# A change to a kernel

A Trainium2 kernel in Tile. Each change is traced through the code before it is run; then its result is given, and at the end why.

## The inputs

From the reference program:

~~~python
D_MODEL = 1024
BATCH = 1
SEQ = 256
DEPTH = 2
CHUNK = 64
HEAD_DIM = 64
N_HEADS = D_MODEL // HEAD_DIM
DECAY_LORA = 64
AAA_LORA = 64
GATE_LORA = 128
GN_EPS = 64e-5
RMS_EPS = 1e-6
Q_BLOCK = 128
D_FF = 3584
N_EXPERTS = 8
TOP_K = 2
MOE_ROW_BLOCK = 256
N_A = (DEPTH + 1) // 2
N_B = DEPTH // 2
kernel_name = 'hybrid_rwkv7_fox_moe_trunk'
_drawn_inputs = setup_inputs
def setup_inputs(seed: int = 0) -> dict:
    key = jax.random.key(seed)
    ks = iter(jax.random.split(key, 40))
    f32 = jnp.float32
    D, H, N, F, E = D_MODEL, N_HEADS, HEAD_DIM, D_FF, N_EXPERTS
    nrm = lambda shape, s: jax.random.normal(next(ks), shape, f32) * s
    uni = lambda shape, lo, hi: jax.random.uniform(next(ks), shape, f32, lo, hi)
    return {
        'x': nrm((BATCH, SEQ, D), 1.0),
        'norm_g': 1.0 + nrm((DEPTH, 2, D), 0.02),
        'final_g': 1.0 + nrm((D,), 0.02),
        'rwkv_mu': uni((N_A, 6, D), 0.0, 1.0),
        'rwkv_w_rkv': nrm((N_A, 3, D, D), D ** -0.5),
        'rwkv_w0': uni((N_A, D), -5.0, 1.0),
        'rwkv_w1': nrm((N_A, D, DECAY_LORA), D ** -0.5),
        'rwkv_w2': nrm((N_A, DECAY_LORA, D), 0.5 * DECAY_LORA ** -0.5),
        'rwkv_a0': nrm((N_A, D), 0.1),
        'rwkv_a1': nrm((N_A, D, AAA_LORA), D ** -0.5),
        'rwkv_a2': nrm((N_A, AAA_LORA, D), 0.5 * AAA_LORA ** -0.5),
        'rwkv_g1': nrm((N_A, D, GATE_LORA), D ** -0.5),
        'rwkv_g2': nrm((N_A, GATE_LORA, D), GATE_LORA ** -0.5),
        'rwkv_k_k': 0.85 + nrm((N_A, D), 0.02),
        'rwkv_k_a': 1.0 + nrm((N_A, D), 0.02),
        'rwkv_r_k': nrm((N_A, H, N), 0.1),
        'rwkv_gn_g': 1.0 + nrm((N_A, D), 0.02),
        'rwkv_gn_b': nrm((N_A, D), 0.02),
        'rwkv_w_o': nrm((N_A, D, D), D ** -0.5),
        'fox_w_in': nrm((N_B, D, 4 * D + H), D ** -0.5),
        'fox_b_f': uni((N_B, H), 1.0, 4.0),
        'fox_q_gain': 1.0 + nrm((N_B, N), 0.02),
        'fox_k_gain': 1.0 + nrm((N_B, N), 0.02),
        'fox_w_o': nrm((N_B, D, D), D ** -0.5),
        'ffn_w_gu': nrm((N_A, D, 2 * F), D ** -0.5),
        'ffn_w_down': nrm((N_A, F, D), F ** -0.5),
        'moe_w_router': nrm((N_B, D, E), D ** -0.5),
        'moe_w_gu': nrm((N_B, E, D, 2 * F), D ** -0.5),
        'moe_w_down': nrm((N_B, E, F, D), F ** -0.5),
    }
def setup_inputs(seed=0):
    import zlib
    import numpy as np
    out = dict(_drawn_inputs(seed))
    spreads = {}
    factors = {'final_g': 2.779,
     'rwkv_k_k': 3.128,
     'rwkv_gn_b': 3.929,
     'fox_q_gain': 8.0,
     'fox_k_gain': 4.17}
    for name, (base, spread) in spreads.items():
        noise = np.random.default_rng([zlib.crc32(name.encode()), seed]).standard_normal(out[name].shape)
        drawn = base * np.exp(spread * noise) if base else spread * noise
        out[name] = __import__('jax').numpy.asarray(drawn.astype(out[name].dtype))
    for name, factor in factors.items():
        out[name] = (out[name] * factor).astype(out[name].dtype)
    return out
~~~

## The kernel

This version passes the check below. Parts that the changes do not touch are left out, as marked.

~~~python
import math
from contextlib import ExitStack
import numpy as np
import concourse.bass as bass
import concourse.tile as tile
from concourse import mybir
from concourse._compat import with_exitstack
F32 = mybir.dt.float32
F32R = mybir.dt.float32r
I32 = mybir.dt.int32
AF = mybir.ActivationFunctionType
ALU = mybir.AluOpType
# ... lines 13 to 15 left out
D = 1024
# ... lines 17 to 20 left out
E = 8
KB = D // 128
# ... lines 23 to 38 left out
    after={'v': 'r'},
# ... lines 40 to 56 left out
for _n, _w in (("ident", 128), ("tri_in", 128), ("tri_ex", 128), ("gmask", 128), ("cind", 2), ("odd16", 1),
# ... lines 58 to 64 left out
def make_consts():
# ... lines 66 to 71 left out
    same = (p // 64) == (j // 64)
    put("ident", p == j)
# ... lines 74 to 91 left out
def tile_trunk(ctx: ExitStack, tc: tile.TileContext, x, norm_g, final_g, mu, w_rkv, w0, w1, w2, a0, a1, a2,
               g1, g2, k_k, k_a, r_k, gn_g, gn_b, w_o, f_w_in, f_bf, f_qg, f_kg, f_wo, ff_gu, ff_dn,
               m_wr, m_gu, m_dn, cst, out, stages=("rwkv", "ffn", "fox", "moe", "fin")):
    nc = tc.nc
    cpool = ctx.enter_context(tc.tile_pool(name="cpool", bufs=1))
    spool = ctx.enter_context(tc.tile_pool(name="spool", bufs=2))
    psum = ctx.enter_context(tc.tile_pool(name="psum", bufs=8, space=PSUM))
    dpool = ctx.enter_context(tc.tile_pool(name="dpool", bufs=1, space=DRAM))
    def ps(name="ps"):
        return psum.tile([128, 512], F32, name=name, tag="ps")
    res = [cpool.tile([128, D], F32, name=f"res{t}") for t in range(2)]
    nc.sync.dma_start(res[0], x[0, 0:128, :])
# ... lines 104 to 108 left out
    def cc(n, lo=0, hi=None, parts=slice(0, 128)):
        a, b = _C[n]
        for rng, t in ctile.items():
            if rng[0] <= a and b <= rng[1]:
                return t[parts, a - rng[0] + lo:(b if hi is None else a + hi) - rng[0]]
        raise KeyError(n)
    nc.sync.dma_start(res[1], x[0, 128:256, :])
    load_consts(cpool, C_RWKV)
    ident = cc("ident")
# ... lines 118 to 121 left out
    NV = 12
    vstack = ExitStack()
    vstack.enter_context(tc.using_default_side("right"))
    vrow = vstack.enter_context(tc.tile_pool(name="vrowp", bufs=1)).tile([NV, D], F32, name="vrow")
# ... lines 126 to 129 left out
    vt = cpool.tile([128, KB, NV], F32, name="vt")
    pv = ps("pv")
    for k in range(KB):
        nc.tensor.transpose(pv[:, k * NV:(k + 1) * NV], vrow[:, k * 128:(k + 1) * 128], ident[:NV, :NV])
    nc.vector.tensor_copy(vt, pv[:, :KB * NV].rearrange("p (k v) -> p k v", v=NV))
    vstack.close()
    def vcol(row, k):
        return vt[:, k, row:row + 1]
    kpn = lambda w: w.rearrange("(k p) n -> p k n", p=128)
    class Weights:
# ... lines 140 to 144 left out
        def load(self):
            while self.free and self.nd < len(self.specs):
# ... lines 147 to 150 left out
                self.raw.append((t, pool))
# ... lines 152 to 161 left out
        def split_next(self):
# ... lines 163 to 165 left out
            self.out.append(hl)
            self.nsp += 1
            if pool is not self.once:
                self.free.append(pool)
# ... lines 170 to 177 left out
        nc.scalar.copy(hi, src)
        nc.vector.tensor_tensor(lo, src, hi.bitcast(F32), ALU.subtract)
    def mm3(o, lh, ll, rh, rl, first, last):
        nc.tensor.matmul(o, lh, rh, start=first, stop=False)
        nc.tensor.matmul(o, lh, rl, start=False, stop=False)
        nc.tensor.matmul(o, ll, rh, start=False, stop=last)
    def mm3s(o, wh, wl, xh, xl, first, last):
        nc.tensor.matmul(o, wh, xh, start=first, stop=False)
        nc.tensor.matmul(o, wh, xl, start=False, stop=False)
        nc.tensor.matmul(o, wl, xh, start=False, stop=last)
    def rms_stats(t):
        ss = spool.tile([128, 2], F32, name="ss", tag="ss", bufs=4)
        for i in range(2):
            nc.scalar.activation(ps("junk"), res[t][:, i * 512:(i + 1) * 512], AF.Square, accum_out=ss[:, i:i + 1])
        rs = spool.tile([128, 1], F32, name="rs", tag="rs", bufs=4)
        nc.vector.tensor_scalar(rs, ss[:, 1:2], 1.0 / D, RMS_EPS, ALU.mult, ALU.add)
        nc.scalar.activation(rs, ss[:, 0:1], AF.Sqrt, bias=rs, scale=1.0 / D)
        nc.vector.reciprocal(rs, rs)
        return rs
    def rms_T(uT, grow, t):
        n = KB // len(uT)
        rs = rms_stats(t)
        for hf in range(2):
            xn = spool.tile([128, 512], F32, name="xn", tag="xn")
            nc.scalar.activation(xn, res[t][:, hf * 512:(hf + 1) * 512], AF.Copy, scale=rs)
            p = ps("ptr")
            for j in range(4):
                nc.tensor.transpose(p[:, j * 128:(j + 1) * 128], xn[:, j * 128:(j + 1) * 128], ident)
            for i in range(4 // n):
                k = hf * 4 + i * n
                nc.vector.tensor_tensor(
                    uT[k // n][:, :, t * 128:(t + 1) * 128],
                    p[:, i * n * 128:(i + 1) * n * 128].rearrange("p (j t) -> p j t", t=128),
                    vt[:, k:k + n, grow:grow + 1].to_broadcast([128, n, 128]), ALU.mult)
    class Norm:
        def __init__(self, grow, u32, uh=None, ul=None):
            self.grow, self.u32, self.uh, self.ul = grow, u32, uh, ul
            self.rs, self.ss, self.late = [None] * 2, {}, []
# ... lines 216 to 223 stand in the diff
            rs, ss = self.rs[t], self.ss[t]
            nc.vector.tensor_scalar(rs, ss[:, 1:2], 1.0 / D, RMS_EPS, ALU.mult, ALU.add)
            nc.scalar.activation(rs, ss[:, 0:1], AF.Sqrt, bias=rs, scale=1.0 / D)
            nc.vector.reciprocal(rs, rs)
        def rows(self, t, hf):
            ts = slice(t * 128, (t + 1) * 128)
            p = ps("ptr")
            for j in range(4):
                k = hf * 4 + j
                nc.tensor.transpose(p[:, j * 128:(j + 1) * 128], res[t][:, k * 128:(k + 1) * 128], ident)
            u = self.u32[hf][:, :, ts]
            nc.vector.tensor_tensor(u, p.rearrange("p (j t) -> p j t", t=128),
                                    vt[:, hf * 4:hf * 4 + 4, self.grow:self.grow + 1].to_broadcast([128, 4, 128]),
                                    ALU.mult)
            if self.uh is not None:
                split(u, self.uh[hf][:, :, ts], self.ul[hf][:, :, ts])
        def added(self, t, hf):
            self.flush()
            self.late.append((t, hf))
        def flush(self):
            for t, hf in self.late:
                with tc.high_priority(offset=AHEAD):
                    self.rows(t, hf)
                    self.stat(t, hf)
                    if hf == 1:
                        self.scale(t)
            self.late = []
        def all(self):
            for t in range(2):
                for hf in range(2):
                    self.added(t, hf)
            self.flush()
        def across(self, pool):
            p = ps("prs")
            for t in range(2):
                nc.tensor.matmul(p[:, t * 128:(t + 1) * 128], self.rs[t].to_broadcast([128, 128]), ident,
                                 start=True, stop=True)
            rsb = pool.tile([128, T], F32, name="rsb")
# ... lines 262 to 266 left out
    def add_res(t, nh, p):
        cs = slice(nh * 512, (nh + 1) * 512)
        with tc.high_priority(offset=AHEAD):
            nc.vector.tensor_tensor(res[t][:, cs], res[t][:, cs], p, ALU.add)
    def out_proj_part(pw, W, k0, a, lhs, norm=None):
        ws = [W.get() for _ in range(2)]
        for t in range(2):
            for nh in range(2):
# ... lines 275 to 277 left out
                if k0 + a == KB:
                    add_res(t, nh, pw[t][nh])
                    norm.added(t, nh)
# ... lines 281 to 287 left out
    def ffn_specs():
        sp = []
        for c in range(7):
            for gu in range(2):
                for kh in range(2):
                    n0 = gu * F + c * 512
                    sp.append((kpn(ff_gu[0])[:, kh * 4:kh * 4 + 4, n0:n0 + 512], (4, 512)))
        return sp + [(dn_view(ff_dn[0])[c], (2, D)) for c in range(14)]
    def fox_specs():
# ... lines 297 to 299 left out
        for c in range(4):
            n0 = 3 * D + c * 256
            sp.append((kpn(f_w_in[0])[:, :, n0:n0 + 256], (8, 256)))
        return sp + op_specs(f_wo[0], 4)
    CH = [(0, 1024), (1024, 1024), (2048, 1024), (3072, 512)]
    def expert_specs(wg, wd):
        sp = []
        for n0, w in CH:
            a = 2048 // w
            for gu in range(2):
                for i in range(KB // a):
                    sp.append((kpn(wg)[:, i * a:(i + 1) * a, gu * F + n0:gu * F + n0 + w], (a, w)))
        dn = dn_view(wd)
        return sp + [(dn[c], (2, D)) for c in range(14)]
    def rwkv():
        es = ExitStack()
        qpool = es.enter_context(tc.tile_pool(name="rq", bufs=8))
        xpool = es.enter_context(tc.tile_pool(name="rx", bufs=2))
        mpool = es.enter_context(tc.tile_pool(name="rm", bufs=2))
        wsp = es.enter_context(tc.tile_pool(name="rws", bufs=OPT["sb"]))
        upool = es.enter_context(tc.tile_pool(name="ru", bufs=OPT["nu"]))
        lpool = es.enter_context(tc.tile_pool(name="rl", bufs=2))
        wraw = es.enter_context(tc.tile_pool(name="rwr", bufs=4))
        U2 = lambda shape, name, dt=F32: upool.tile(shape, dt, name=name, tag="u")
        h3 = lambda a: a.rearrange("p (h d) -> p h d", d=HD)
        half = lambda c: slice(64 * (c % 2), 64 * (c % 2) + 64)
# ... lines 326 to 332 left out
        def free(n, kind):
            stock[kind].extend([now[0]] * n)
# ... lines 335 to 338 left out
        def weave(parts):
# ... lines 340 to 353 left out
            while live:
                best = None
                for it in list(live):
                    while it[3] is not None and it[3][0] in "WBUQ":
# ... lines 358 to 370 left out
                    if it[3] is None:
# ... lines 372 to 381 left out
                    if best is None or t < best[0] - OPT["slack"]:
                        best = t, it
                if best is None:
                    assert it[3] is None, ["no part can go on", {k: len(v) for k, v in stock.items()},
# ... lines 386 to 395 left out
                else:
                    end = t + (pe_cost(t, cost, 1.0 if weight is None else weight) if eng == "P" else cost)
# ... lines 398 to 408 left out
        hw = lpool.tile([65, T], F32, name="hw", bufs=1)
        ha = lpool.tile([65, T], F32, name="ha", bufs=1)
        hg = lpool.tile([128, T], F32, name="hg", bufs=1)
        nc.gpsimd.memset(hw[64:65, :], 1.0)
        nc.gpsimd.memset(ha[64:65, :], 1.0)
        def lora_w(parts, name):
            w = qpool.tile([128, KB, 128], F32, name=name, tag="Q")
            wm = qpool.tile([128, KB, 128], F32, name=name + "m", tag="Q")
            for src, n, c0, m in parts:
                nc.scalar.dma_start(w[:, :, c0:c0 + m], kpn(src))
                nc.vector.tensor_tensor(wm[:, :, c0:c0 + m], w[:, :, c0:c0 + m],
                                        vt[:, :, 4 + n:5 + n].to_broadcast([128, KB, m]), ALU.mult)
# ... lines 421 to 432 left out
        def lora_wa():
            yield "B", 1
            p = []
            yield from lora1(lwa, p.append)
# ... lines 437 to 443 left out
        def lora_g():
# ... lines 445 to 447 left out
            yield from lora1(lg, p.append)
# ... lines 449 to 512 left out
        def weights():
            ns = []
            for i, key in enumerate(wkey):
# ... lines 516 to 522 left out
                ns.append(i)
# ... lines 524 to 532 left out
        def mm(o, x, w, first, last):
            if w[1] is None:
# ... lines 535 to 539 left out
        def project():
            for n, (key, nh) in enumerate(OPT["proj"]):
                yield "B", 2
                pp = [ps("pp") for _ in range(2)]
                for i in range(4):
                    yield "W", ("w", n * 4 + i), ("x", key, i)
                    x = xs[key, i]
                    for t in range(2):
                        yield "P", 1.72 if x[1] is None else 1.3
                        for j in range(2):
                            sl = (slice(None), j, slice(t * 128, t * 128 + 128))
                            mm(pp[t], [None if a is None else a[sl] for a in x],
                               [None if a is None else a[:, j, :] for a in wts[n * 4 + i]],
# ... lines 553 to 556 left out
                    if last(2, "x", key, i) and (key != "k" or i % 2 == 1):
                        free(1 if x[1] is None else 2, "Q" if key == "k" else "U")
# ... lines 559 to 580 left out
        def bonus(nh, t):
# ... lines 582 to 584 left out
            nc.gpsimd.tensor_tensor(h3(v), h3(v), bsum[nh, t][:, :, None].to_broadcast([128, 8, HD]), ALU.mult)
# ... lines 586 to 591 left out
        def decay_w(nh):
# ... lines 593 to 595 left out
            cs = slice(nh * 512, (nh + 1) * 512)
            w2s, a2s = U2([65, 512], "w2s"), U2([65, 512], "a2s")
            yield "D", (0.4, 0.05, 0.4, 0.05, 0.73, 0.73, 0.73)
            nc.scalar.dma_start(w2s[0:64, :], w2[0][:, cs])
            nc.scalar.dma_start(w2s[64:65, :], w0[:, cs])
            nc.scalar.dma_start(a2s[0:64, :], a2[0][:, cs])
            nc.scalar.dma_start(a2s[64:65, :], a0[:, cs])
# ... lines 603 to 606 left out
            Mab[nh] = mpool.tile([64, 4, 8, 64], F32, name="Mab")
            nhc[nh] = w2s, a2s, kkb, kab, rkb
            mark("dw", nh)
        def operands(nh, t):
# ... lines 611 to 613 left out
            ts = slice(t * 128, (t + 1) * 128)
# ... lines 615 to 649 left out
            nc.scalar.activation(sq, kk, AF.Square)
# ... lines 651 to 664 left out
            nc.vector.tensor_tensor(h3(kk), h3(kk), rn[:, :, None].to_broadcast([128, 8, HD]), ALU.mult)
# ... lines 666 to 696 left out
            bsum[nh, t] = lpool.tile([128, 8], F32, name="bs", tag=f"bs{nh}{t}", bufs=1)
# ... lines 698 to 700 left out
        def transposed(nh, t, src, o):
# ... lines 702 to 704 left out
            for j in range(4):
                js = slice(j * 128, (j + 1) * 128)
                nc.tensor.transpose(pa[:, js], src[:, js], ident)
# ... lines 708 to 713 left out
        def bkt(nh, t):
            yield "W", ("BK", nh, t)
            for c in (2 * t, 2 * t + 1):
# ... lines 717 to 719 left out
                for j in range(4):
                    js = slice(j * 128, (j + 1) * 128)
                    nc.tensor.transpose(pb[:, js], BK[nh, c][:, js], ident)
# ... lines 723 to 729 left out
        def grams(nh, t):
            for c in (2 * t, 2 * t + 1):
# ... lines 732 to 734 left out
                for par in range(2):
# ... lines 736 to 743 left out
                    h4 = slice(par * 4, par * 4 + 4)
                    for r0, t0, t1, dst in ((0, 0, 64, Mab[nh][:, c, h4, :]), (0, 64, 128, Mrb[nh, c][:, h4, :]),
                                            (64, 0, 128, q[64:128, :, c % 2, :])):
                        yield "V", cost_v(4 * (t1 - t0))
                        mk = cc("gmask", t0, t1, parts=slice(r0, r0 + 64))
                        nc.vector.tensor_tensor(dst, pg3[r0:r0 + 64, :, t0:t1],
                                                mk[:, None, :].to_broadcast([64, 4, t1 - t0]), ALU.mult)
# ... lines 751 to 753 left out
        def solve(nh):
# ... lines 755 to 757 left out
            rows = lambda b: slice(32 * b, 32 * b + 32)
# ... lines 759 to 767 left out
            pr = [slice(0, 64), slice(64, 128)]
# ... lines 769 to 774 left out
            for s in range(1, 31):
                n, w = (s + 1) // 2, 31 - s
                yield "V", 0.25 + 2 * n * w / 960
                tm = lpool.tile([128, 128], F32, name="tm", tag="tm", bufs=2)
                tm = tm[:, 0:n * w].rearrange("p (a b) -> p a b", b=w)
                nc.vector.tensor_tensor(tm, W[:, 0:n, s:s + 1].to_broadcast([128, n, w]),
                                        U[:, s:s + 1, s + 1:32].to_broadcast([128, n, w]), ALU.mult)
# ... lines 782 to 797 left out
            for hf in range(2):
                hq = slice(16 * hf, 16 * hf + 16)
# ... lines 800 to 808 left out
                for j in range(16):
                    nc.tensor.matmul(pB[0:32, j * 32:(j + 1) * 32], m2[rows(0), 16 * hf + j, rows(1)], x11[:, j, :],
# ... lines 811 to 814 left out
                for j in range(16):
                    nc.tensor.matmul(pW[0:32, j * 32:(j + 1) * 32], bsb[:, j, :], w22[:, 16 * hf + j, :],
# ... lines 817 to 821 left out
                for c in (2 * hf, 2 * hf + 1):
                    mark("solve", nh, c)
        def chain(nh, par):
            g3 = lambda a: h3(a)[:, par:8:2, :]
            yield "W", ("v", nh)
            for c in range(4):
# ... lines 828 to 837 left out
                PCb = PC[nh][:, par:8:2, c:c + 1].to_broadcast([64, 4, 64])
# ... lines 839 to 844 left out
                if c < 3:
                    yield "G", cost_g(256), "i"
                    sp = lpool.tile([64, 4, 64], F32, name="sp", tag="sp", bufs=3)
                    nc.gpsimd.tensor_tensor(sp, g3(v)[0:64], PCb, ALU.mult)
                yield "A", cost_a(256)
                rh = lpool.tile([64, 256], F32, name="rh", tag="rh", bufs=3)
# ... lines 851 to 858 left out
                if c < 3:
# ... lines 860 to 866 left out
                    tmp = lpool.tile([64, 4, 64], F32, name="st", tag="st", bufs=2)
# ... lines 868 to 880 left out
        def gates(nh):
# ... lines 882 to 902 left out
        def finish(nh, t):
            yield "W", ("chain", nh, 0, 2 * t + 1), ("chain", nh, 1, 2 * t + 1), ("gate", nh), ("bonus", nh, t)
            y = yt[nh, t]
            yield "U", 4
            st = lpool.tile([128, 16], F32, name="gst", tag="gst", bufs=3)
            mean, rstd = st[:, 0:8], st[:, 8:16]
            yield "V", 2 * cost_v(512) + 0.07
            nc.vector.tensor_reduce(mean, h3(y), AX.X, ALU.add)
            nc.vector.tensor_scalar(mean, mean, 1.0 / HD, None, ALU.mult)
            nc.vector.tensor_tensor(h3(y), h3(y), mean[:, :, None].to_broadcast([128, 8, HD]), ALU.subtract)
            yield "A", cost_a(512)
            sq = U2([128, 512], "ysq")
            nc.scalar.activation(sq, y, AF.Square)
            yield "V", cost_v(512), "i"
            nc.vector.tensor_tensor(y, y, gnb[nh], ALU.mult)
            yield "V", cost_v(512)
            nc.vector.tensor_reduce(rstd, h3(sq), AX.X, ALU.add)
            yield "A", 0.2, "q"
            nc.scalar.activation(rstd, rstd, AF.Sqrt, bias=epsr[:, 0:1], scale=1.0 / HD)
            yield "V", 0.07 + 2 * cost_v(512)
            nc.vector.reciprocal(rstd, rstd)
            nc.vector.tensor_tensor(h3(y), h3(y), rstd[:, :, None].to_broadcast([128, 8, HD]), ALU.mult)
            nc.vector.tensor_tensor(y, y, vsb[nh, t], ALU.add)
            yield "B", 1
            yield "P", 0.44
            p = ps("pz")
            ts = slice(t * 128, (t + 1) * 128)
            for j in range(4):
                nc.tensor.transpose(p[:, j * 128:(j + 1) * 128], y[:, j * 128:(j + 1) * 128], ident)
            yield "V", 0.85
            z = U2([128, 4, 128], "z")
            for j in range(4):
                nc.vector.scalar_tensor_tensor(z[:, j, :], p[:, j * 128:(j + 1) * 128], vcol(10, nh * 4 + j),
                                               gT[nh, j // 2][:, j % 2, ts], ALU.add, ALU.mult)
            free(1, "B")
            zh[nh, t] = U2([128, 4, 128], f"zh{nh}{t}", F32R)
            zl[nh, t] = U2([128, 4, 128], f"zl{nh}{t}", F32R)
            yield "A", cost_a(512)
            nc.scalar.copy(zh[nh, t], z)
            yield "V", cost_v(512)
            nc.vector.tensor_tensor(zl[nh, t], z, zh[nh, t].bitcast(F32), ALU.subtract)
            free(6 if last(2, "fin", nh) else 4, "U")
            mark("fin", nh, t)
        def outp():
            pw = None
            n = len(wkey) - 8
            for i in range(0, 8, 2):
                if i % 4 == 0:
                    yield "W", ("fin", i // 4, 0), ("fin", i // 4, 1)
                if pw is None:
# ... lines 953 to 972 left out
        parts = dict(c00=chain(0, 0), c01=chain(0, 1), c10=chain(1, 0), c11=chain(1, 1), s0=solve(0), s1=solve(1),
                     d=diff(), h=lora_wa(), hg=lora_g(), xk=mixed("k", 1), xr=mixed("r", 0), xv=mixed("v", 2),
                     w=weights(), L=loads(), F=project(), ev=evacuate(), O=outp(),
                     g0=gates(0), g1=gates(1), D0=decay_w(0), D1=decay_w(1))
        for nh in range(2):
            for t in range(2):
                parts.update({f"o{nh}{t}": operands(nh, t), f"b{nh}{t}": bkt(nh, t), f"m{nh}{t}": grams(nh, t),
                              f"f{nh}{t}": finish(nh, t), f"v{nh}{t}": bonus(nh, t)})
# ... lines 981 to 984 left out
    def ffn(W, npool, next_norm):
        es = ExitStack()
        pool = es.enter_context(tc.tile_pool(name="ff", bufs=1, reuse_waits="tile"))
        W.split_ahead()
        norm = Norm(1, *norm_tiles(npool))
        norm.all()
        uh, ul = norm.uh, norm.ul
        rot = es.enter_context(tc.tile_pool(name="ffr", bufs=2, reuse_waits="tile"))
# ... lines 993 to 995 left out
        for c in range(7):
            pgu = [[ps("pgu") for _ in range(2)] for _ in range(2)]
            for gu in range(2):
                ws = [W.get() for _ in range(2)]
                for t in range(2):
                    ts = slice(t * 128, (t + 1) * 128)
# ... lines 1002 to 1009 left out
            for t in range(2):
                sg = spool.tile([128, 512], F32, name="sg", tag="xn")
                nc.scalar.activation(sg, pgu[0][t], AF.Silu, scale=norm.rs[t])
                hm = rot.tile([128, 512], F32, name="hm")
                nc.vector.scalar_tensor_tensor(hm, pgu[1][t], norm.rs[t], sg, ALU.mult, ALU.mult)
                def transposes(c=c, t=t, hm=hm):
                    p = ps("pht")
                    for j in range(4):
                        nc.tensor.transpose(p[:, j * 128:(j + 1) * 128], hm[:, j * 128:(j + 1) * 128], ident)
                    ts = slice(t * 128, (t + 1) * 128)
                    split(p.rearrange("p (j t) -> p j t", j=4), hh[c][:, :, ts], hl[c][:, :, ts])
                late.append(transposes)
        acc = [[ps("acc") for _ in range(2)] for _ in range(2)]
        norm2 = next_norm()
        for cs_ in [[c] for c in range(12)] + [[12, 13]]:
            ws = {c: W.get() for c in cs_}
            for t in range(2):
                ts = slice(t * 128, (t + 1) * 128)
                for nh in range(2):
                    ns = slice(nh * 512, (nh + 1) * 512)
# ... lines 1030 to 1043 left out
    def fox(W, npool, norm, norm2):
        es = ExitStack()
        pool = es.enter_context(tc.tile_pool(name="fx", bufs=1, reuse_waits="tile"))
        rot = es.enter_context(tc.tile_pool(name="fxr", bufs=2, reuse_waits="tile"))
# ... lines 1048 to 1052 left out
        gains = pool.tile([64, 2], F32, name="gains")
        nc.gpsimd.dma_start(gains[:, 0:1], f_qg.rearrange("o d -> d o"))
        nc.gpsimd.dma_start(gains[:, 1:2], f_kg.rearrange("o d -> d o"))
        nc.gpsimd.tensor_scalar(gains[:, 0:1], gains[:, 0:1], HD ** -0.5, None, ALU.mult)
        u32, uh, ul = norm.u32, norm.uh, norm.ul
        rs = norm.rs
# ... lines 1059 to 1062 left out
        def forget():
            for t in range(2):
# ... lines 1065 to 1070 left out
                nc.vector.scalar_tensor_tensor(z, p[:, 0:H], rs[t], bfb, ALU.mult, ALU.add)
# ... lines 1072 to 1086 left out
        def tokmajor(sink):
            pp = [ps("pp") for _ in range(2)]
            ws = [W.get() for _ in range(2)]
            for t in range(2):
                ts = slice(t * 128, (t + 1) * 128)
# ... lines 1092 to 1096 left out
        def qk_norm(t, pp):
            sq = ps("sq")
            nc.scalar.activation(sq, pp, AF.Square, scale=rs[t])
# ... lines 1100 to 1103 left out
            nc.vector.tensor_scalar(rq, rq, rs[t], None, ALU.mult)
            qn = rot.tile([128, 512], F32, name="qn", tag="qn", bufs=4)
            nc.vector.tensor_tensor(h3(qn), h3(pp), rq[:, :, None].to_broadcast([128, 8, HD]), ALU.mult)
            return qn
        def qk_T(dst, gi, nh, qns):
            for t in range(2):
                p = ps("pqt")
                for j in range(4):
                    nc.tensor.transpose(p[:, j * 128:(j + 1) * 128], qns[t][:, j * 128:(j + 1) * 128], ident)
                for par in range(2):
                    h0 = nh * 8 + par
                    nc.scalar.activation(dst[0:64, h0:h0 + 7:2, t * 128:(t + 1) * 128],
                                         p[par * 64:par * 64 + 64, :].rearrange("p (h t) -> p h t", t=128), AF.Copy,
                                         scale=gains[:, gi:gi + 1])
# ... lines 1118 to 1121 left out
        def og():
            wh, wl = W.get()
            p = ps("pog")
            for fb in range(2):
                fs = slice(fb * 128, (fb + 1) * 128)
# ... lines 1127 to 1130 left out
            nc.vector.tensor_tensor(s, p.rearrange("p (a t) -> p a t", a=2),
                                    rsb[:, None, :].to_broadcast([128, 2, T]), ALU.mult)
            nc.scalar.activation(s, s, AF.Tanh, scale=0.5)
            ogs.append(s)
        S, ST, PO = {}, {}, {}
        def scores(h):
# ... lines 1137 to 1139 left out
            s = S[h] = rot.tile([128, 384], F32, name="s", tag="qn", bufs=4)
            m = rot.tile([128, 4], F32, name="m", tag="m", bufs=4)
            for i, (a, b) in enumerate(((0, 128), (128, 384))):
                mk = cc("amask", 128, 256) if i == 0 else cc("amask")
                nc.vector.tensor_tensor_reduce(out=s[:, a:b], in0=pS[:, a:b], in1=mk, scale=1.0, scalar=-3e38,
                                               op0=ALU.add, op1=ALU.max, accum_out=m[:, i:i + 1])
            nc.vector.tensor_scalar(m[:, 0:2], m[:, 0:2], -1.0, None, ALU.mult)
            for i, (a, b) in enumerate(((0, 128), (128, 384))):
                nc.scalar.activation(s[:, a:b], s[:, a:b], AF.Exp, bias=m[:, i:i + 1], accum_out=m[:, 2 + i:3 + i])
# ... lines 1149 to 1151 left out
        def probT(h):
            s = S.pop(h)
            pT = ps("pT")
            for j in range(3):
                nc.tensor.transpose(pT[:, j * 128:(j + 1) * 128], s[:, j * 128:(j + 1) * 128], ident)
            ST[h] = rot.tile([128, 384], F32, name="sT", tag="sT", bufs=3)
            nc.scalar.copy(ST[h], pT[:, 0:384])
        def values(h):
# ... lines 1160 to 1163 left out
            hs, r = slice(h * 64, (h + 1) * 64), slice(hx * 64, hx * 64 + 64)
            nc.tensor.matmul(po[r, 0:T], vtm[0][:, hs], sT[:, 0:256], start=True, stop=False)
            nc.tensor.matmul(po[r, 128:T], vtm[1][:, hs], sT[:, 256:384], start=False, stop=True)
            if hx == 1:
                of = rot.tile([128, T], F32, name="of")
                nc.vector.scalar_tensor_tensor(of, ogs[pair // 2][:, pair % 2, :], 1.0, po[:, 0:T], ALU.add, ALU.mult)
                if pair % 4 == 0:
                    oh[pair // 4] = npool.tile([128, 4, T], F32R, name=f"oh{pair // 4}", tag=f"u32{pair // 4}")
                split(of, oh[pair // 4][:, pair % 4, :], ol[pair // 4][:, pair % 4, :])
        pend = None
        for gi, dst in ((1, kT), (0, qT)):
            for nh in range(2):
                qns = tokmajor(qk_norm)
                if pend is None:
                    forget()
                else:
                    if gi == 1:
                        cumul()
                        rsb = norm.across(pool)
                    qk_T(*pend)
                pend = (dst, gi, nh, qns)
        for nh in range(2):
            tokmajor(lambda t, pp: nc.scalar.activation(vtm[t][:, nh * 512:(nh + 1) * 512], pp, AF.Copy, scale=rs[t]))
            if nh == 0:
                qk_T(*pend)
        pw = None
        for step in range(H + 3):
            if step < H:
                scores(step)
            if step % 2 == 0 and step < 8:
                og()
            if 2 <= step < H + 2:
                probT(step - 2)
            if 3 <= step:
                values(step - 3)
            if step == 12:
                norm2.u32 = [npool.tile([128, 4, T], F32, name=f"mu32{i}", tag=f"ul{i}") for i in range(2)]
                pw = [[ps("pwo") for _ in range(2)] for _ in range(2)]
                out_proj_part(pw, W, 0, 4, lambda k, t: (oh[0][:, k % 4, t * 128:(t + 1) * 128],
                                                         ol[0][:, k % 4, t * 128:(t + 1) * 128]))
        out_proj_part(pw, W, 4, 4, lambda k, t: (oh[1][:, k % 4, t * 128:(t + 1) * 128],
# ... lines 1205 to 1211 stand in the diff
        W.more(hpool, 3, once=True)
        W.more(mob, NRB)
        pool = es.enter_context(tc.tile_pool(name="mo", bufs=1, reuse_waits="tile"))
        gate = pool.tile([128, 2, E], F32, name="gate")
        pos = pool.tile([128, 2, E], F32, name="pos")
        rot = es.enter_context(tc.tile_pool(name="mor", bufs=2, reuse_waits="tile"))
        small = lambda shape, name: pool.tile(shape, F32, name=name)
        prep = ExitStack()
        prep.enter_context(tc.high_priority(offset=AHEAD))
        lg, rk = small([128, 2, E], "lg"), small([128, 2, E], "rk")
        m1, m2, sel, tm = (small([128, 2, E], n) for n in ("m1", "m2", "sel", "tmE"))
        vv = small([128, 4, 2], "vv")
        B4 = [128, E, E]
        for t in range(2):
            p = ps("plg")
            for k in range(KB):
                nc.tensor.matmul(p[:, 0:E], norm.u32[k // 4][:, k % 4, t * 128:(t + 1) * 128], wr[:, k, :],
                                 start=(k == 0), stop=(k == KB - 1))
            nc.vector.tensor_scalar(lg[:, t, :], p[:, 0:E], norm.rs[t], None, ALU.mult)
            other = lg[:, t, None, :].to_broadcast(B4)
            mine = lg[:, t, :, None].to_broadcast(B4)
            gt, eq = (spool.tile([128, 512], F32, name=n, tag="xn")[:, 0:E * E].rearrange("p (a b) -> p a b", a=E)
                      for n in ("gt", "eq"))
            nc.vector.tensor_tensor(eq, other, mine, ALU.is_equal)
            nc.vector.tensor_tensor(eq, eq, cc("tie").rearrange("p (a b) -> p a b", a=E), ALU.mult)
            nc.vector.tensor_tensor(gt, other, mine, ALU.is_gt)
            nc.vector.tensor_tensor(gt, gt, eq, ALU.add)
            nc.vector.tensor_reduce(rk[:, t, :], gt, AX.X, ALU.add)
            nc.vector.tensor_scalar(sel[:, t, :], rk[:, t, :], 1.5, None, ALU.is_lt)
        p = ps("pp0")
        nc.tensor.matmul(p[:, 0:E], cc("tri_strict"), sel[:, 0, :], start=True, stop=True)
        nc.tensor.matmul(p[:, E:2 * E], cc("ones"), sel[:, 0, :], start=True, stop=False)
        nc.tensor.matmul(p[:, E:2 * E], cc("tri_strict"), sel[:, 1, :], start=False, stop=True)
        nc.vector.scalar_tensor_tensor(pos, p[:, 0:2 * E].rearrange("p (t e) -> p t e", e=E), 1.0, sel,
                                       ALU.add, ALU.mult)
        nc.vector.tensor_scalar(pos, pos, 1.0, None, ALU.subtract)
        uh, ul = ([npool.tile([128, D], F32R, name=f"m{n}{t}", tag=f"{n}{t}") for t in range(2)] for n in ("uh", "ul"))
        for hf in range(2):
            cs = slice(hf * 512, (hf + 1) * 512)
            p = ps("pgb")
            for j in range(4):
                nc.tensor.matmul(p[:, j * 128:(j + 1) * 128],
                                 vt[:, hf * 4 + j, 3:4].to_broadcast([128, 128]), ident, start=True, stop=True)
            for t in range(2):
                u = spool.tile([128, 512], F32, name="mu_", tag="xn")
                nc.vector.scalar_tensor_tensor(u, res[t][:, cs], norm.rs[t], p, ALU.mult, ALU.mult)
                split(u, uh[t][:, cs], ul[t][:, cs])
        def gates():
# ... lines 1260 to 1270 left out
            nc.vector.tensor_tensor(gate, m1, vv[:, 3, :, None].to_broadcast([128, 2, E]), ALU.mult)
            nc.vector.tensor_tensor(tm, m2, vv[:, 2, :, None].to_broadcast([128, 2, E]), ALU.mult)
            nc.vector.tensor_tensor(gate, gate, tm, ALU.add)
        p = ps("pcn")
        for t in range(2):
            nc.tensor.matmul(p[:, 0:E], cc("ones"), sel[:, t, :], start=(t == 0), stop=(t == 1))
        cnti = pool.tile([1, E], I32, name="cnti")
        nc.vector.tensor_copy(cnti, p[0:1, 0:E])
        short = small([128, E], "short")
        nc.vector.tensor_scalar(short, p[:, 0:E], 64.5, None, ALU.is_lt)
        fold = pool.tile([128, 128], F32R, name="fold")
        nc.vector.tensor_copy(fold[:, 0:127:2], ident[:, 1:128:2])
        nc.vector.tensor_scalar(fold[:, 1:128:2], ident[:, 1:128:2], 0.0, None, ALU.mult)
        evens = ident.rearrange("p (s a) -> p a s", a=2)
        slots = pool.tile([128, 2, 128], F32, name="slots")
        prep.close()
        def gather(pcols, shorts):
            n = len(pcols)
            ohs = npool.tile([128, 2, 2, 2, 128], F32R, name="ohs", tag="u320")
# ... lines 1290 to 1295 left out
            g = rot.tile([128, KB, 2, 128, 2], F32R, name="xg", bufs=1)
# ... lines 1297 to 1307 left out
            for i in range(n):
                for t in range(2):
                    nc.tensor.transpose(po[:, (i * 2 + t) * 128:(i * 2 + t + 1) * 128], ohs[:, 1, t, i, :].bitcast(F32),
                                        ident)
# ... lines 1312 to 1316 left out
        def pair(W, many, blocks, lhs, out, arms, todo):
            ws = [W.get() for _ in range(2)]
            def passes(short):
# ... lines 1320 to 1327 left out
                for f in arms:
                    f(short)
            if many is None:
                passes(False)
            else:
                with tc.If(many > 64) as arm:
                    passes(False)
                with arm.Else():
                    passes(True)
            for f in todo:
                f()
        def folded(p, b):
            gc = npool.tile([128, 512], F32R, name="gc", tag=f"u32{b}")
            nc.scalar.copy(gc, p)
            return lambda short: short and mm(p, fold, gc, last=True)
        def up_chunk(c, W, g, i, many, todo, arms):
            n0, w = CH[c]
            nb, a = w // 512, 2048 // w
            todo, arms = list(todo), list(arms)
            pgu, sgs, pht = [], [], []
            def first_half():
                for b in range(nb):
                    sg = spool.tile([128, 512], F32, name="sg", tag="xn")
                    nc.scalar.activation(sg, pgu[0][b], AF.Silu)
                    sgs.append(sg)
# ... lines 1353 to 1355 left out
            def transposes(is_short):
                pht[:] = pht or [ps("pht") for _ in range(nb)]
                for b in range(nb):
                    for j in range(4):
# ... lines 1360 to 1362 left out
                        else:
                            nc.tensor.transpose(o, x, ident)
# ... lines 1365 to 1368 left out
            for gu in range(2):
                p = [ps("pgu") for _ in range(nb)]
                pgu.append(p)
                for q in range(KB // a // 2):
                    blocks = [(ti, j, (q * 2 + ti) * a + j) for ti in range(2) for j in range(a)]
                    pair(W, many, blocks, lambda k: g[:, k, i], p, arms.pop(0) if arms else [],
                         ([first_half] if gu == 1 and q == 0 else []) + (todo.pop(0) if todo else []))
                arms = [[folded(x, b) for b, x in enumerate(p)] + (arms.pop(0) if arms else [])]
            return [[second_half], [parts]], [arms[0], [transposes]]
        def down(W, many, todo, arms):
            acc = [ps("acc") for _ in range(2)]
            todo, arms = list(todo), list(arms)
            for q in range(7):
                blocks = [(ti, j, (q * 2 + ti) * 2 + j) for ti in range(2) for j in range(2)]
                pair(W, many, blocks, lambda f: hidden(f // 4)[:, f % 4], acc, arms.pop(0) if arms else [],
                     todo.pop(0) if todo else [])
            return acc
        def scatter(acc, ohT, i, gcol):
            y = [npool.tile([128, 2, 512], F32R, name="y", tag=f"u32{nh}") for nh in range(2)]
            for nh in range(2):
                split(acc[nh], y[nh][:, 0], y[nh][:, 1])
            for t in range(2):
                for nh in range(2):
                    cs = slice(nh * 512, (nh + 1) * 512)
                    p = ps("psc")
                    nc.tensor.matmul(p, ohT[:, i, t, :], y[nh][:, 0], start=True, stop=False)
                    nc.tensor.matmul(p, ohT[:, i, t, :], y[nh][:, 1], start=False, stop=True)
                    nc.vector.scalar_tensor_tensor(res[t][:, cs], p, gcol(t), res[t][:, cs], ALU.mult, ALU.add)
        hx = []
        def hidden(c):
            while len(hx) <= c:
                t = (hpool if hx else pool).tile([128, 2, 4, 128, 2], F32R, name="hx", tag="raw" if hx else "hx")
                hx.extend((t[:, 0], t[:, 1]))
            return hx[c]
        def most():
            mx = pool.tile([128, 1], F32, name="mx")
            nc.vector.tensor_reduce(mx, pos.rearrange("p t e -> p (t e)"), AX.X, ALU.max)
            p = ps("pmx")
            nc.tensor.transpose(p[0:1, 0:128], mx, ident)
            mi = pool.tile([1, 1], F32, name="mi")
            nc.vector.tensor_reduce(mi, p[0:1, 0:128], AX.X, ALU.max)
            mii = pool.tile([1, 1], I32, name="mii")
            nc.vector.tensor_copy(mii, mi)
            return nc.values_load(mii, min_val=0, max_val=T - 1)
        ec = pool.tile([128, 1], F32, name="ec")
        nc.gpsimd.memset(ec, 0.0)
# ... lines 1415 to 1421 stand in the diff
                todo, arms = up_chunk(c, W, g[1], e % 2, many, todo, arms)
# ... lines 1423 to 1428 stand in the diff
            if e == 0:
                top = most()
        for fs in todo:
# ... lines 1432 to 1439 stand in the diff
                pg = rot.tile([128, 2, 2], F32, name="pg")
                for t in range(2):
                    nc.vector.tensor_scalar(pick[:, t, :], cc("iota", 0, E), ec, None, ALU.is_equal)
                for i, src in ((0, pos), (1, gate)):
                    nc.vector.tensor_tensor(prod, pick, src, ALU.mult)
                    nc.vector.tensor_reduce(pg[:, i, :], prod, AX.X, ALU.add)
                nc.vector.tensor_scalar(ec, ec, 1.0, None, ALU.add)
                nc.vector.tensor_scalar(pg[:, 0, :], pg[:, 0, :], 128.0, None, ALU.subtract)
                g = gather([lambda t: pg[:, 0, t:t + 1]], [cc("iota", 0, 1)])
                dyn = lambda w: w[0, bass.ds(e, 1)].rearrange("o d n -> (o d) n")
                W2 = Weights([wraw] * NRA + [mob] * NRB, W.sp, expert_specs(dyn(m_gu), dyn(m_dn)), 2)
                todo, arms = [], []
# ... lines 1452 to 1458 stand in the diff
            rwkv()
    wes = ExitStack()
    tpool = lambda name, bufs: tc.tile_pool(name=name, bufs=bufs, reuse_waits="tile")
    fpool = wes.enter_context(tpool("fn", 1))
    wraw = wes.enter_context(tpool("wraw", NRA))
    specs = []
    if "ffn" in stages:
        specs += ffn_specs()
    if "fox" in stages:
        specs += fox_specs()
    if "moe" in stages:
        for e in range(E):
            specs += expert_specs(m_gu[0, e], m_dn[0, e])
    wsp = [wes.enter_context(tpool("wsph", NWH)), wes.enter_context(tpool("wspl", NWL))]
    W = Weights([wraw] * NRA, wsp, specs, 2)
    W.load()
    mpool = wes.enter_context(tpool("mn", 1))
    wr = mpool.tile([128, KB, E], F32, name="wr")
# ... lines 1477 to 1488 stand in the diff
        norm_fox = ffn(W, fpool, next_norm)
    else:
        norm_fox = next_norm()
        norm_fox.all()
    if "fox" in stages:
        fox(W, fpool, norm_fox, norm_moe)
    else:
# ... lines 1496 to 1522 stand in the diff
        'moe_w_router', 'moe_w_gu', 'moe_w_down']
_OUTS = [((1, 256, 1024), 'float32')]
def kernel(**inputs):
    import numpy as _np
    import concourse.bacc as _bacc
    import concourse.tile as _tile
    from concourse import mybir as _mybir
    from concourse.bass_utils import run_bass_kernel_spmd as _run
    nc = _bacc.Bacc("TRN2", target_bir_lowering=False, num_devices=1)
    arrays, args = {}, []
    for name in _INS + ['consts']:
        a = make_consts() if name == 'consts' else _np.ascontiguousarray(inputs[name])
        arrays[f"in_{name}_dram"] = a
        args.append(nc.dram_tensor(f"in_{name}_dram", a.shape, _mybir.dt.from_np(a.dtype), kind="ExternalInput").ap())
    for i, (shape, dtype) in enumerate(_OUTS):
        dt = _mybir.dt.from_np(_np.dtype(dtype))
        args.append(nc.dram_tensor(f"out_{i}_dram", shape, dt, kind="ExternalOutput").ap())
    with _tile.TileContext(nc) as tc:
        tile_trunk(tc, *args)
    r = _run(nc, [arrays], core_ids=[0])
    return r.results[0]["out_0_dram"]
~~~

## The check

Each version is built for the chip and then run in the instruction-level simulator with its race detector on. The run must end, and the outputs must be finite and agree with the reference within bounds. A version can fail by a data race, a semaphore race, a deadlock, NaN or inf, wrong values, a read of memory that it has not written, or a refusal by the build. The simulator fills memory that was never written with NaN and refuses most reads of bytes that still belong to an earlier tile. Tile gives a tile its slot at its first write; tiles of one tag take their slots in the order in which the code first writes them, while other ready work may be reordered; a deadlock over slots is found when the kernel is built.

## Change 1, to the kernel above

~~~diff
--- before.py
+++ after.py
@@ -216,8 +216,8 @@
         def stat(self, t, hf):
             if hf == 0 and t not in self.ss:
                 self.ss[t] = spool.tile([128, 2], F32, name="ss", tag="ss", bufs=4)
-            nc.scalar.activation(ps("junk"), res[t][:, hf * 512:(hf + 1) * 512], AF.Square,
-                                 accum_out=self.ss[t][:, hf:hf + 1])
+            junk = ps("junk") if self.grow is not None else spool.tile([128, 512], F32, name="junk", tag="xn")
+            nc.scalar.activation(junk, res[t][:, hf * 512:(hf + 1) * 512], AF.Square, accum_out=self.ss[t][:, hf:hf + 1])
         def scale(self, t):
             if self.rs[t] is None:
                 self.rs[t] = spool.tile([128, 1], F32, name="rs", tag="rs", bufs=4)
@@ -1205,7 +1205,7 @@
                                                  ol[1][:, k % 4, t * 128:(t + 1) * 128]), norm2)
         norm2.flush()
         es.close()
-    def moe(W, npool, mpool, norm, last_stats):
+    def moe(W, npool, mpool, norm, last_gains, finish):
         es = ExitStack()
         mob = es.enter_context(tc.tile_pool(name="mob", bufs=NRB, reuse_waits="tile"))
         hpool = es.enter_context(tc.tile_pool(name="mhp", bufs=3, reuse_waits="tile"))
@@ -1415,7 +1415,7 @@
         pcol = lambda e: lambda t: pos[:, t, e:e + 1]
         with tc.high_priority(offset=AHEAD):
             g = gather([pcol(0), pcol(1)], [short[:, 0:1], short[:, 1:2]])
-        todo, arms = [[gates]], []
+        todo, arms, gains = [[gates]], [], []
         for e in range(E):
             many = nc.values_load(cnti[0:1, e:e + 1], engines=(mybir.EngineType.PE,), min_val=0, max_val=T)
             for c in range(len(CH)):
@@ -1423,6 +1423,8 @@
             nxt = {}
             if e % 2 == 1 and e + 1 < E:
                 todo.append([lambda: nxt.update(g=gather([pcol(e + 1), pcol(e + 2)], [short[:, e + 1:e + 2], short[:, e + 2:e + 3]]))])
+            if e == E - 1:
+                todo += [[], [lambda: gains.extend(last_gains())]]
             acc = down(W, many, todo, arms)
             todo, arms = [[lambda acc=acc, o=g[0], e=e: scatter(acc, o, e % 2, lambda t: gate[:, t, e:e + 1])]], []
             g = nxt.get("g", g)
@@ -1432,8 +1434,9 @@
             for f in fs:
                 f()
         nc.scalar.activation(small([128, 1], "pre"), acc[1][:, 0:1], AF.Sqrt, bias=epsq, scale=0.0)
-        last_stats()
-        with tc.If(top > 127):
+        with tc.If(top < 128) as arm:
+            finish(gains)
+        with arm.Else():
             with tc.For_i(0, E, 1) as e:
                 pick = rot.tile([128, 2, E], F32, name="pick")
                 prod = rot.tile([128, 2, E], F32, name="prod")
@@ -1452,7 +1455,7 @@
                 for c in range(len(CH)):
                     todo, arms = up_chunk(c, W2, g[1], 0, None, todo, arms)
                 scatter(down(W2, None, todo, arms), g[0], 0, lambda t: pg[:, 1, t:t + 1])
-            last_stats()
+            finish(last_gains())
         es.close()
     if "rwkv" in stages:
         with tc.manual_schedule():
@@ -1477,12 +1480,28 @@
     load_consts(mpool, C_MOE)
     nc.gpsimd.dma_start(wr, kpn(m_wr[0]))
     fin = Norm(None, None)
-    def last_stats():
+    def last_gains():
+        ps_ = []
         if "fin" in stages:
-            for t in range(2):
+            for hf in range(2):
+                p = ps("pfg")
+                for j in range(4):
+                    nc.tensor.matmul(p[:, j * 128:(j + 1) * 128],
+                                     vt[:, hf * 4 + j, 11:12].to_broadcast([128, 128]), ident, start=True, stop=True)
+                ps_.append(p)
+        return ps_
+    def finish(gains):
+        for t in range(2):
+            if "fin" in stages:
                 for hf in range(2):
                     fin.stat(t, hf)
                 fin.scale(t)
+            for hf in range(2):
+                cs = slice(hf * 512, (hf + 1) * 512)
+                o = res[t][:, cs]
+                if "fin" in stages:
+                    nc.vector.scalar_tensor_tensor(o, o, fin.rs[t], gains[hf], ALU.mult, ALU.mult)
+                nc.sync.dma_start(out[0, t * 128:(t + 1) * 128, cs], o)
     norm_moe = Norm(3, None)
     next_norm = lambda: Norm(2, *norm_tiles(fpool))
     if "ffn" in stages:
@@ -1496,27 +1515,10 @@
         norm_moe.u32 = [fpool.tile([128, 4, T], F32, name=f"mu32{i}", tag=f"ul{i}") for i in range(2)]
         norm_moe.all()
     if "moe" in stages:
-        moe(W, fpool, mpool, norm_moe, last_stats)
+        moe(W, fpool, mpool, norm_moe, last_gains, finish)
     if "moe" not in stages:
-        last_stats()
+        finish(last_gains())
     wes.close()
-    if "fin" in stages:
-        gains = []
-        for hf in range(2):
-            p = ps("pfg")
-            for j in range(4):
-                nc.tensor.matmul(p[:, j * 128:(j + 1) * 128],
-                                 vt[:, hf * 4 + j, 11:12].to_broadcast([128, 128]), ident, start=True, stop=True)
-            gains.append(p)
-    opool = ctx.enter_context(tc.tile_pool(name="out", bufs=4))
-    for t in range(2):
-        for hf in range(2):
-            cs = slice(hf * 512, (hf + 1) * 512)
-            o = res[t][:, cs]
-            if "fin" in stages:
-                o = opool.tile([128, 512], F32, name="o")
-                nc.vector.scalar_tensor_tensor(o, res[t][:, cs], fin.rs[t], gains[hf], ALU.mult, ALU.mult)
-            nc.sync.dma_start(out[0, t * 128:(t + 1) * 128, cs], o)
 _INS = ['x', 'norm_g', 'final_g', 'rwkv_mu', 'rwkv_w_rkv', 'rwkv_w0', 'rwkv_w1', 'rwkv_w2', 'rwkv_a0', 'rwkv_a1',
         'rwkv_a2', 'rwkv_g1', 'rwkv_g2', 'rwkv_k_k', 'rwkv_k_a', 'rwkv_r_k', 'rwkv_gn_g', 'rwkv_gn_b', 'rwkv_w_o',
         'fox_w_in', 'fox_b_f', 'fox_q_gain', 'fox_k_gain', 'fox_w_o', 'ffn_w_gu', 'ffn_w_down',
~~~

### Trace

1. Hunks in order.
 - `stat`: the junk destination becomes SBUF, `spool` tag `xn`, when `grow` is None. Otherwise it is still a `ps` bank.
 - `moe` signature: two callables replace one.
 - `gains = []` is added.
 - For e = 7 two entries are appended to `todo`, the second of which calls `last_gains`. This touches two `ps` banks.
 - The tail becomes `tc.If(top < 128)` with `finish(gains)`, and an `Else` with the expert loop and `finish(last_gains())`.
 - `last_gains` and `finish` are defined. `finish` writes `res` in place and sends `res` to `out`.
 - The old epilogue and its pool `out` are removed.

2. The junk tile. `fin = Norm(None, None)` is the one visible Norm with a None `grow`; the others use 1, 2 and 3. Its shape [128, 512] F32 matches other `xn` tiles (`xn`, `sg`, `mu_`), so the tag does not grow. Four junk tiles go through two slots, each written by one ScalarE `activation` and never read, so a slot comes back when that instruction ends. The operands are legal: SBUF in, SBUF out, accumulator [128, 1]. The last earlier holder of the tag is the `sg` tile from the last chunk, read by `second_half` and then by `transposes`, which run in `down` at q = 0 and q = 1. No holder waits on a later tile, so no cycle forms.

3. Does `last_gains` really run during the last `down`? `up_chunk` returns `[[second_half], [parts]]`, length 2. At e = 7 the test `e + 1 < E` is false, so the gather entry is absent. After `todo += [[], [lambda...]]` the length is 4. `down` has seven trips, popping one entry each: q = 0 `second_half`, q = 1 `parts`, q = 2 nothing, q = 3 `last_gains`, q = 4 to 6 nothing. The list `gains` is therefore filled with two tiles before `finish(gains)` is traced.

4. PSUM slots, tag `ps`, eight banks. At q = 0 of the last `down`: `acc` takes 2, the up half of chunk 3 (w = 512, nb = 1) holds 1. At q = 1 `pht` takes 1, and `parts` follows in `todo`; its body is left out. At q = 3 `pfg` takes 2. Even with nothing else returned that is 6. Afterwards `scatter` first reads both `acc` banks in `split`, then writes `psc` four times, each read by its own `scalar_tensor_tensor`. With `gains` held (2) and `acc[1]` held (1, because `pre` reads `acc[1]` later), five banks remain for four `psc`. The `pre` activation needs no bank. No wait closes on itself.

5. The matmuls in `last_gains`. Each of four writes a 128-column block with `start=True, stop=True`. The Trainium skill's PSUM page says that a first matmul clears bits over the bank but not data, and nothing accumulates here, so the four blocks stand. Sources are `vt[:, hf*4+j, 11:12]`, written by the `tensor_copy` of `pv` and in `cpool`, and `ident`, loaded by `load_consts(cpool, C_RWKV)`. Both remain live. The product broadcasts gain d along all partitions: out[m, n] = sum over p of vt[p] * ident[p, n] = vt[n]. That is the same arithmetic as the removed block.

6. Is the wait between TensorE and the reading VectorE lost, since gains are now made before the `If`? The tile is written outside and read within the block; Tile tracks both accesses and derives the dependency. No manual semaphore is removed with the old block.

7. `finish` for t = 0: `stat` hf 0 creates `ss[0]` and writes column 0, hf 1 writes column 1, `scale` makes `rs`, writes it from column 1, then Sqrt with column 0, then the reciprocal. Only then are halves 0 and 1 of `res[0]` overwritten. Could an overwrite reach a row before its sum of squares is taken? Both `stat` reads precede the writes in program order, and the writes need `rs`, which needs both columns. For t = 1 the tile is separate. The value is res * rs * g, as before.

8. Operand legality: `scalar_tensor_tensor(o, o, fin.rs[t], gains[hf], ...)` has one SBUF and one PSUM tensor, so only one tensor comes from PSUM. Output and input are the identical pattern, with two tensor streams, so the two-port split for one source does not apply. The DMA then reads `res[t][:, cs]` from SBUF after the write, ordered by the tile dependency, and covers `out` with four disjoint blocks. In the taken arm nothing writes `res` later.

9. The branch condition. `top` is an integer from 0 to 255; `top < 128` is the exact complement of `top > 127`. `values_load(mii, ...)` names no engines, unlike the load of `many`, which names PE only. The old `If` already enclosed work on several engines, DMA included, so this register served them. Whether the default covers the sync engine is not shown, though the old block's body included weight loading whose issuing lines are left out.

10. Does the second arm see state left by the first at trace time? `fin.ss[t]` and `fin.rs[t]` are created while tracing the first arm, and the second arm reuses these Python objects. At run time the second arm rewrites both columns of `ss` before `scale` reads them, and `rs` is fully written before use. No value from the untaken arm is read. The slots are first taken in the `If` arm and kept through the `Else`; how Tile accounts for that, and for the release of `gains` whose only reader sits in the first arm, is not stated. If `gains` stayed held, the loop would have six banks: `up_chunk` at w = 1024 needs gate 2, previous up 2 and `pht` 2, and the previous up and `pht` are consumed by the todo of the gate half, before the new up half is written. Six suffices on that count, apart from the `gather` bodies left out.

11. Is `Else` directly after its `If`? Nothing stands between the two `with` statements. The loop inside `Else` was inside an `If` before, so nesting depth is unchanged. Its `finish(last_gains())` follows the loop, so it uses the completed `res`.

12. Names and lifetimes. `finish` inside `rwkv` is a nested local and does not touch the outer one. `moe` receives its own by parameter. `out` in `finish` is the kernel argument, since the `out` parameter of `pair` is local there. The removed `opool` leaves no remaining user in the printed lines. `res` lies in `cpool`, which outlives `wes.close()`.

13. Weighing. Arithmetic, slot counts, operand rules and ordering all close on printed lines. The riskiest new access is the in-place write of `res` with PSUM `gains` inside the conditional arm; `fin.scale(t)` placed after both `stat` calls, together with the tracked dependency on `pfg`, closes it. The remaining doubt is how tiles cross from one arm to the other, a matter of builder bookkeeping that no line shows failing. A pass is forecast.

Verdict before the run: it passes the check (chance of passing: 80 in 100).

### Result

The version deadlocked.

~~~text
DeadlockException: Deadlock detected!
Tile pgx_16042 (needed by I-16012, BassTileLoopBlock from kernel.py::1440) is waiting for a slot of tag 'ps' of pool 'psum' (bufs=8); only 2 of that tag's slots are held (by pfg_15812, pfg_15817), but this control-flow block can't start until as many are free as its body uses.
If the tiles on a line above must be live at the same time, raise bufs= for their tag or give some of them another tag.
  line 1542, in kernel: with _tile.TileContext(nc) as tc:
~~~

## Trying a fix

The message says that the loop block, which contains the needed `pgx`, cannot start: `pfg_15812` and `pfg_15817` hold two of the eight slots of tag `ps`, so six are free, and its body uses more. Step 10 saw the two held banks but let six suffice by counting live tiles. The start rule asks for all slots that the body uses, and the body makes many more than six `ps` tiles. The two holders come from `gains.extend(last_gains())`. Their only reader is `finish(gains)` in the first arm, and they stay held when the loop in `Else` is due. A repair must empty both banks before `tc.If`, yet keep the early gains. `hidden` makes tiles in halves; `down` reads chunks 0 to 6, so half 7 offers 1024 fp32 of already held SBUF, exactly two gains.

~~~diff
--- before.py
+++ after.py
@@ -1425,5 +1425,10 @@
                 todo.append([lambda: nxt.update(g=gather([pcol(e + 1), pcol(e + 2)], [short[:, e + 1:e + 2], short[:, e + 2:e + 3]]))])
             if e == E - 1:
-                todo += [[], [lambda: gains.extend(last_gains())]]
+                def keep_gains():
+                    for hf, p in enumerate(last_gains()):
+                        gk = hidden(7)[:, 2 * hf:2 * hf + 2].rearrange("p j t a -> p (j t a)").bitcast(F32)
+                        nc.vector.tensor_copy(gk, p)
+                        gains.append(gk)
+                todo += [[], [keep_gains]]
             acc = down(W, many, todo, arms)
             todo, arms = [[lambda acc=acc, o=g[0], e=e: scatter(acc, o, e % 2, lambda t: gate[:, t, e:e + 1])]], []
~~~

The two `pfg` banks now return after their copies, inside the last `down`, so none of the eight is held when the loop starts. No SBUF is added and the copies keep full fp32. The risks are the F32 view on an F32R tile, left-out lines that may use half 7, and `fin.ss` and `fin.rs`, first written in one arm and used again in the other, which the deadlock may have hidden. None looks likely to fail. Chance of passing: 77 in 100.

The patched version was refused by the build.

~~~text
DOES NOT COMPILE: [INTERNAL_ERROR] [NCC_INLA001] Unhandled exception with message: === BIR verification failed ===
Reason: Instruction output is consumed by FP32r matmult I-6607 but is not rounded to FP32r
Instruction: I-15822
Opcode: TensorCopy
Instruction Source: (TensorCopy: I-15822)Source Kernel "kernel:"File "kernel.py",line 1430
Output index: 0
Argument AP:
Access Pattern: [[2048,128],[1,512]]
Offset: 1024
Memory Location: {hx_6379}@SB<0,181600>(128x8192)#Internal DebugInfo: <hx_6379||[128, 2, 4, 128, 2]>
~~~

### A second try, on top of the first

The first cause held: the deadlock is gone, and the build now reaches the verifier. The new refusal comes from the patch of the first try, which fell short. It names I-15822, the `tensor_copy` of `keep_gains`, writing 512 elements at offset 1024 of `hx_6379`. The matmul I-6607 consumes that location as FP32r, so a `tensor_copy` to it is expected to round, although the copied bytes belong to the spare half. A repair that keeps the gains in the `hx` tiles has to store rounded values without losing the gain's low bits. `split` does so with a high and a low part, 1024 elements for each gain. One pair fits in chunk 7, the other in chunk 0, which trip q = 0 of `down` reads last, before q = 3. The first arm then adds the parts into `ps` tiles of its own, whose users all lie in that arm.

~~~diff
--- before.py
+++ after.py
@@ -1427,6 +1427,6 @@
                 def keep_gains():
                     for hf, p in enumerate(last_gains()):
-                        gk = hidden(7)[:, 2 * hf:2 * hf + 2].rearrange("p j t a -> p (j t a)").bitcast(F32)
-                        nc.vector.tensor_copy(gk, p)
+                        gk = [hidden(7 * hf)[:, 2 * i:2 * i + 2].rearrange("p j t a -> p (j t a)") for i in range(2)]
+                        split(p, gk[0], gk[1])
                         gains.append(gk)
                 todo += [[], [keep_gains]]
@@ -1441,5 +1441,10 @@
         nc.scalar.activation(small([128, 1], "pre"), acc[1][:, 0:1], AF.Sqrt, bias=epsq, scale=0.0)
         with tc.If(top < 128) as arm:
-            finish(gains)
+            sums = []
+            for gh, gl in gains:
+                p = ps("pfs")
+                nc.vector.tensor_tensor(p, gh.bitcast(F32), gl.bitcast(F32), ALU.add)
+                sums.append(p)
+            finish(sums)
         with arm.Else():
             with tc.For_i(0, E, 1) as e:
~~~

Both parts are written as F32R by the same `split` that serves `y`, so the rounding rule is met; their sum restores the gain to nearly fp32. The loop still starts with no `pfg` bank held, and its chunks rewrite chunk 0 before reading it. The new risks are the two `pfs` banks in the first arm, which must return at its end, and chunk 0 being read in one arm and rewritten in the other. Both look small. Chance of passing: 84 in 100.

The patched version passed the check.

The run confirms that no gain bank blocks the loop block and that FP32r rounding is met. A run takes only one arm of the `If`, and the output does not say which, so the values of the other arm are not shown. The patched version was not run on a chip. The patch cures the fault for the check and keeps the early gains, at the price of two splits and two additions. That the loop's "chunks rewrite chunk 0 before reading it" rests on left-out lines of `parts`.

## Why change 1 failed

The rule that decides the first failure is the message's own: a control-flow block starts only when as many slots of a tag are free as its body uses. A slot taken outside the conditional is subtracted even when its only reader lies in the other arm. The message does not say why it is still held there; likely its release waits on that reader or on the whole conditional. Before the change the gain tiles were made after the conditional, so none was held when the loop block was due.

The second failure came from the first patch, and its rule is the verifier's. A value that `tensor_copy` writes in a location that an FP32r matmul consumes must be written rounded to FP32r, and an fp32 view of spare bytes in the same tile does not escape this.

On a chip. The build stops while the instructions are being ordered, so no program exists and nothing reaches a chip.

The trace in hindsight. Step 10 came to the place and closed it wrongly. It asked what happens "If `gains` stayed held", found six banks left, and said "Six suffices on that count". It counted tiles live at one time in `up_chunk`, left out the `acc` pair and the `psc` tiles, and set the gather's own banks aside because their lines are not printed.

Step 4 asked only about the static part before the conditional, so its "No wait closes on itself" did not cover the loop block. Step 6 is not wrong about the data dependency, but that dependency says nothing of who holds the tile's slot for the other arm. Step 13's "slot counts ... all close on printed lines" was therefore untrue. It named the in-place write of `res` as the riskiest access, while the fault lay in the doubt it set aside as "builder bookkeeping". The in-place write stands unchanged in the patched version, which passed.

The printed code showed the danger: eight slots in all, two held from outside, and a loop body with `pgu`, `pht`, `acc` and `psc` all on one tag. The rule for starting the block is printed only in the message.

To carry over. When a tile from outside a control-flow block that the block's body does not use is still held as that block is due to start, subtract its slot from the tag's `bufs` and compare the rest with what the block's body uses. A tile first written before a conditional and read in one arm can be held when a block in the other arm is due.
